# A change to a kernel

A Trainium2 kernel in raw Bass. Each change is traced through the code before it is run; then its result is given, and at the end why.

## The inputs

From the reference program:

~~~python
D_MODEL = 1024
BATCH = 1
SEQ = 1024
DEPTH = 1
DEC_BATCH = 1
DEC_SEQ = 256
PAST_LEN = 128
HEAD_DIM = 64
N_Q_HEADS = 16
N_KV_HEADS = 4
GQA_GROUP = N_Q_HEADS // N_KV_HEADS
ATTN_WIDTH = N_Q_HEADS * HEAD_DIM
KV_WIDTH = N_KV_HEADS * HEAD_DIM
WINDOW = 128
BLOCK = 128
ROPE_THETA = 10000.0
SSM_HEADS = 8
SSM_HEAD_DIM = 64
SSM_INNER = SSM_HEADS * SSM_HEAD_DIM
SSM_GROUPS = 2
SSM_STATE = 128
SSM_CONV = 5
SSM_CHUNK = 128
XBC_WIDTH = SSM_INNER + 2 * SSM_GROUPS * SSM_STATE
DT_WIDTH = 2 * SSM_HEADS
N_MEM = 256
MEM_HEADS = 4
MEM_HEAD_DIM = 128
MEM_WIDTH = MEM_HEADS * MEM_HEAD_DIM
MIX_WIDTH = ATTN_WIDTH + SSM_INNER + MEM_WIDTH
IN_WIDTH = ATTN_WIDTH + 2 * KV_WIDTH + SSM_INNER + XBC_WIDTH + DT_WIDTH + MEM_WIDTH
D_FF = 2816
FFN_CONV = 3
EPS = 1e-6
kernel_name = "hymba_window_ssd_memory_encoder"
~~~

The reference program's inputs, by name, type and shape:

~~~text
x_prompt: float32 [1, 1024, 1024]
x_sample: float32 [1, 256, 1024]
mem_prompt: float32 [1, 256, 1024]
mem_sample: float32 [1, 256, 1024]
norm1_w: float32 [1, 1024]
w_in: float32 [1, 1024, 3600]
q_norm_w: float32 [1, 64]
k_norm_w: float32 [1, 64]
attn_sink: float32 [1, 16]
ssm_conv_w: float32 [1, 5, 1024]
ssm_conv_b: float32 [1, 1024]
ssm_dt_bias: float32 [1, 2, 8]
ssm_A_log: float32 [1, 2, 8]
ssm_D: float32 [1, 8]
ssm_norm_w: float32 [1, 512]
mem_norm_w: float32 [1, 1024]
w_mem_kv: float32 [1, 1024, 1024]
mq_norm_w: float32 [1, 128]
mk_norm_w: float32 [1, 128]
w_out: float32 [1, 2048, 1024]
norm2_w: float32 [1, 1024]
w_ffn_up: float32 [1, 1024, 5632]
ffn_conv_w: float32 [1, 3, 5632]
ffn_conv_b: float32 [1, 5632]
w_ffn_down: float32 [1, 2816, 1024]
~~~

## The kernel

This version passes the check below. Parts that the changes do not touch are left out, as marked.

~~~python
import concourse.bass as bass
from concourse import mybir
from contextlib import ExitStack
import numpy as np
FP32 = mybir.dt.float32
F32R = mybir.dt.float32r
ALU = mybir.AluOpType
ACT = mybir.ActivationFunctionType
AX = mybir.AxisListType
P = 128
D = 1024
KC = D // P
SEQ, DEC = 1024, 256
TP, TS = SEQ // P, DEC // P
NT = TP + TS
TOK = NT * P
NMT = 4
HQ, HKV, DH = 16, 4, 64
# ... lines 19 to 22 left out
NF = F // P
EPS = 1e-6
PW = 512
# ... lines 26 to 33 left out
class Bufs:
# ... lines 35 to 37 left out
    def sb(self, name, shape, dt=FP32):
        return self.ctx.enter_context(self.nc.sbuf_tensor(name, shape, dt))
    def ps(self, name, shape):
        return self.ctx.enter_context(self.nc.psum_tensor(name, shape, FP32))
    def sem(self, name):
        self.own.append(self.held.enter_context(self.nc.semaphore(name)))
        return self.own[-1]
    def sems(self, name, n):
        return [self.sem(f"{name}{i}") for i in range(n)]
# ... lines 47 to 81 left out
def norm_transpose(nc, tag, parts, ident_dram, src):
    tiles = sum(count for _, count, _, _ in parts)
    with ExitStack() as ctx:
        b = Bufs(nc, ctx)
        ident = b.sb(f"{tag}_ident", [P, P])
# ... lines 87 to 89 left out
        junk = b.sb(f"{tag}_junk", [P, 2, D])
# ... lines 91 to 153 left out
        def _(dve):
# ... lines 155 to 160 left out
            def low(t, s, hi, lo, t0):
                dve.wait_ge(hi_done, t + 1)
                cols = ds((t - t0) * P, P)
# ... lines 164 to 197 left out
def projections(nc, hi, lo, memory_tokens, w_in, w_mem, proj, k_twice, mem_proj, xbc_c, acs_rows, small, ident_dram, tri_dram,
                rope_dram, conv_dram, R):
    PIECES, RAW, BANKS = 4, 2, 7
# ... lines 201 to 208 left out
    with ExitStack() as ctx:
        b = Bufs(nc, ctx)
        raw = b.sb("pj_raw", [P, RAW, rows, PW])
# ... lines 212 to 217 left out
        ident = b.sb("pj_ident", [H2, H2])
# ... lines 219 to 230 left out
        w_hi_done, w_split = b.sem("pj_whid"), b.sem("pj_split")
# ... lines 232 to 234 left out
        taps_loaded, zeroed, tapped = b.sem("cv_const"), b.sem("cv_zero"), b.sem("cv_tap")
# ... lines 236 to 634 left out
        def _(act):
# ... lines 636 to 706 left out
            def turned_back(i):
# ... lines 708 to 716 left out
                a.activation(b_tok, b_ps, ACT.Copy).then_inc(S["b"], 1)
# ... lines 718 to 753 left out
        self.ident = b.sb("at_ident", [P, P])
# ... lines 755 to 773 left out
        self.ident = far("me_ident", [P, P])
# ... lines 775 to 786 left out
def attention(nc, proj, early, mem_proj, mem_early, ident_dram, mix_t):
    WIN = 3 * P
    with ExitStack() as ctx:
        b = Bufs(nc, ctx)
        ident, mask, k_two, v_sb, sinkb, q_raw = early.ident, early.mask, early.k_two, early.v, early.sink, early.q_raw
# ... lines 792 to 811 left out
        q_loaded, memory_loaded = b.sems("at_ql", 2), b.sem("me_early")
# ... lines 813 to 838 left out
        def _(pool):
            b.clear_previous(pool)
            g = nc.gpsimd
            def queries(t, s):
                pool.wait_ge(S["qhi"], t + 1)
                g.tensor_tensor(q_two[:, :, 1].bitcast(F32R), q_raw[:, s], q_two[:, :, 0],
                                ALU.subtract).then_inc(S["qlo"], 1)
# ... lines 846 to 854 left out
        def high(act, t, s):
# ... lines 856 to 859 left out
            nc.scalar.activation(q_two[:, :, 0].bitcast(F32R), q_raw[:, s], ACT.Copy).then_inc(S["qhi"], 1)
        def q_evac(act, s, c, n):
            act.wait_ge(S["x"], n)
            nc.scalar.activation(qt[:, s, 4 * c:4 * c + 4], x_ps[:, c % 2], ACT.Copy).then_inc(S["xcopy"], 1)
        @block.scalar
        def _(act):
# ... lines 866 to 872 left out
            def tile(t, s):
# ... lines 874 to 877 left out
                for h in range(HQ):
# ... lines 879 to 882 left out
                    nc.scalar.activation(pr[:, h % 4, 0:w], sm[:, h, 0:w], ACT.Exp, bias=nm[:, s, h:h + 1],
                                         scale=-1.0, accum_out=rowsum[:, s, h:h + 1]).then_inc(S["e"], 1)
# ... lines 885 to 890 left out
            def output_evac(t, c, u):
# ... lines 892 to 894 left out
                nc.scalar.activation(ot[:, 4 * c * P:4 * (c + 1) * P], x_ps[:, c], ACT.Copy).then_inc(S["xcopy"], 1)
                if c == 1:
                    act.wait_ge(S["xcopy"], u)
                    dst = mix_t[t] if isinstance(t, int) else mix_t[ds(t, 1)]
                    act.dma_start(dst[..., 0:KC * P], ot[:, :]).then_inc(stored, 16)
# ... lines 900 to 904 left out
        def _(dve):
# ... lines 906 to 908 left out
            for t in range(NT):
                cols = slice(t * P, (t + 1) * P)
                dve.wait_ge(S["khi"], t + 1)
                v.tensor_tensor(kt_lo[:, :, cols], key_bank(t), kt_hi[:, :, cols].bitcast(FP32),
                                ALU.subtract).then_inc(S["klo"], 1)
# ... lines 914 to 928 left out
            def tile(t, s):
# ... lines 930 to 933 left out
                for h in range(HQ):
# ... lines 935 to 942 left out
                    v.tensor_tensor_reduce(out=sm[:, h, 1:1 + w], in0=s_ps[:, h % 2, 0:w],
                                           in1=mask[:, k0 * P:k0 * P + w],
                                           scale=-(DH ** -0.5), scalar=nsink[:, h:h + 1], op0=ALU.add,
# ... lines 946 to 956 left out
        def _(pe):
# ... lines 958 to 999 left out
            def tile(t, s):
# ... lines 1001 to 1005 left out
                for h in range(HQ):
# ... lines 1007 to 1009 left out
                    cols = slice(c0, c0 + w) if isinstance(c0, int) else ds(c0, w)
# ... lines 1011 to 1035 left out
def memory(nc, proj, early, mix_t, w_out, first):
# ... lines 1037 to 1040 left out
    with ExitStack() as ctx:
        b = Bufs(nc, ctx)
        ident, k_n, v_sb, q_n = early.ident, early.k_n, early.v, early.q_n
# ... lines 1044 to 1061 left out
        q_loaded = b.sems("me_ql", 2)
        w_loaded, mix_loaded = b.sems("wf_rawl", 2), b.sem("wf_mixl")
        w_hi_done, w_split = b.sem("wf_whid"), b.sem("wf_wsplit")
# ... lines 1065 to 1067 left out
        def steps(body, first=0, last=NT):
# ... lines 1069 to 1073 left out
        def _(sp):
            def load(t, s):
# ... lines 1076 to 1078 left out
                if t >= 2:
                    sp.wait_ge(w_split, t - 1)
                sp.dma_start(first.raw[:, s], w_out[t * P:(t + 1) * P, :]).then_inc(w_loaded[s], 16)
                if t in MIX_LOADS:
# ... lines 1083 to 1085 left out
                    sp.dma_start(first.mix[:, :, :], mix_t[n][:, 0:first.CHUNKS * P]).then_inc(mix_loaded, 16)
# ... lines 1087 to 1095 left out
        def _(act):
            a = nc.scalar
            for i in range(2):
                for m in range(2):
                    act.wait_ge(S["kt"], 2 * i + m + 1)
                    k = 2 * i + m
                    a.activation(kt[:, :, k * P:(k + 1) * P], (t_ps[:, 0:2] if m == 0 else t_ps[:, 2:4]
                                 ).rearrange("p a b c -> p (a b) c"), ACT.Copy).then_inc(S["kcopy"], 1)
            def q_copy(t):
# ... lines 1105 to 1107 left out
                a.activation(qt[:, :, :], q_ps[:, :, :], ACT.Copy).then_inc(S["qcopy"], 1)
# ... lines 1109 to 1126 left out
            def mix_high(n):
                act.wait_ge(mix_loaded, 16 * n + 16)
                a.activation(first.m_hi[:, n], first.mix[:, :, :], ACT.Copy).then_inc(m_hi_done, 1)
            def store(t):
# ... lines 1131 to 1133 left out
                a.activation(ot[:, :], ot_ps[:, :, :], ACT.Copy).then_inc(S["otcopy"], 1)
# ... lines 1135 to 1142 left out
        def _(dve):
# ... lines 1144 to 1149 left out
            def scale(t):
# ... lines 1151 to 1176 left out
            def weights(k):
# ... lines 1178 to 1183 left out
                v.tensor_tensor(w_lo, w, w_hi.bitcast(FP32), ALU.subtract).then_inc(w_split, 1)
            def mix_low(n):
                dve.wait_ge(m_hi_done, n + 1)
                v.tensor_tensor(first.m_lo[:, n], first.mix[:, :, :], first.m_hi[:, n].bitcast(FP32),
                                ALU.subtract).then_inc(m_split, 1)
# ... lines 1189 to 1266 left out
def ssm_forward(nc, proj, xbc_c, acs_rows, ident_dram, small, R, mix_t, k_twice, mask_dram, ahead):
    XW = NS * PS
    with ExitStack() as ctx:
        b = Bufs(nc, ctx)
        ident, wn, xc = R["turn_ident"], R["norm_w"], R["xc"]
# ... lines 1272 to 1300 left out
        loaded, z_loaded, rows_loaded = b.sems("sf_l", 2), b.sems("sf_zl", 2), b.sems("sf_rl", 2)
# ... lines 1302 to 1305 left out
        def order(engine, body, reset=None):
# ... lines 1307 to 1405 left out
        def _(pool):
# ... lines 1407 to 1411 left out
            def rstd_of(t, first=False):
                pool.wait_ge(S["sq"], t + 1)
                g.tensor_tensor(mse[:, :], ms[:, :], eps[:, :], ALU.add).then_inc(S["pow"], 1)
# ... lines 1415 to 1430 left out
        def _(act):
# ... lines 1432 to 1439 left out
            def store(t, first=False):
# ... lines 1441 to 1443 left out
                a.activation(ot[:, :], t_ps[:, :, :], ACT.Copy).then_inc(S["tcopy"], 1)
# ... lines 1445 to 1447 left out
            def body(t, s):
# ... lines 1449 to 1453 left out
                a.activation(b_tok[:, :, :], m_ps[:, 0:2], ACT.Copy).then_inc(S["bcopy"], 1)
                a.activation(x_tok[:, :, :], x_ps[:, :, :], ACT.Copy).then_inc(S["xcopy"], 1)
                act.wait_ge(S["acs"], t + 1)
                for d in range(2):
# ... lines 1458 to 1468 left out
                    a.activation(drop[:, d], drop[:, d], ACT.Exp, scale=-1.0).then_inc(S["e"], 1)
# ... lines 1470 to 1477 left out
        def _(dve):
# ... lines 1479 to 1481 left out
            def gate(t, s):
                dve.wait_ge(S["diag"], t + 1)
                dve.wait_ge(S["y"], 2 * t + 2)
                v.tensor_tensor(hp(y[:, s]), hp(y[:, s]), g_ps[:, :, :], ALU.add).then_inc(S["gated"], 1)
# ... lines 1486 to 1494 left out
            def body(t, s):
# ... lines 1496 to 1522 left out
                v.tensor_tensor(y[:, s], y[:, s], yb, ALU.add).then_inc(S["y"], 1)
# ... lines 1524 to 1527 left out
                v.tensor_tensor(state[:, :, :], scaled[:, :, :], s_ps[:, :, :], ALU.add).then_inc(S["h"], 1)
# ... lines 1529 to 1538 left out
            def reset(k):
                if k:
                    dve.wait_ge(S["h"], 2 * TP)
# ... lines 1542 to 1546 left out
class FirstWeights:
    CHUNKS = KC + 2
    REST = TOK - D
    def __init__(self, nc, ctx, h_hi, h_lo):
        b = Bufs(nc, ctx)
        self.h = (h_hi, h_lo)
        self.raw = b.sb("wo_raw", [P, 2, D])
        self.mix = b.sb("wo_mix", [P, self.CHUNKS, P])
        self.m_hi = b.sb("wo_mhi", [P, 2, self.CHUNKS, P], F32R)
        self.m_lo = b.sb("wo_mlo", [P, 2, self.CHUNKS, P], F32R)
    def columns(self, buf, k, c0, n):
        if k < KC:
            return buf[:, k, c0:c0 + n]
        row = (k - KC) * (D // self.REST) + c0 // self.REST
# ... lines 1561 to 1567 stand in the diff
        b = Bufs(nc, ctx)
        w1_hi = b.sb("wo_hi", [P, CHUNKS[1], D], F32R)
        w1_lo = b.sb("wo_lo", [P, CHUNKS[1], D], F32R)
        ident = b.sb("wo_ident", [P, P])
        wt = b.sb("wo_wt", [P, KC])
        xn = b.sb("wo_xn", [P, D])
        ms = b.sb("wo_ms", [P, NT])
        mse = b.sb("wo_mse", [P, NT])
        rstd = b.sb("wo_rstd", [P, NT])
        half_ = b.sb("wo_half", [P, 1])
# ... lines 1578 to 1583 stand in the diff
        const_loaded = b.sem("wo_const")
        w_hi_done, w_split = b.sem("wo_whid"), b.sem("wo_wsplit")
        m_hi_done, m_split = b.sem("wo_mhid"), b.sem("wo_msplit")
        multiplied, added = b.sem("wo_mm"), b.sem("wo_added")
# ... lines 1588 to 1594 stand in the diff
                return x1_prompt[:, ds(t, 1), :]
            return x1_prompt[:, t:t + 1, :] if t < TP else x1_sample[:, t - TP:t - TP + 1, :]
        def turned_tile(t):
            return x1_tile(t).rearrange("p o (k n) -> p (o k) n", n=P)
# ... lines 1599 to 1608 stand in the diff
        def tile_of(buf, t):
            return buf[:, t:t + 1] if isinstance(t, int) else buf[:, ds(t, 1)]
        @block.sync
        def _(sp):
            def chunk(k, s):
                if k >= CHUNKS[0] + 2:
                    sp.wait_ge(w_split, k - CHUNKS[0] - 1)
                rows = slice(k * P, (k + 1) * P)
                sp.dma_start(raw[:, s], w_out[rows, :]).then_inc(w_loaded[s], 16)
            x_v = x_dram.rearrange("(t p) d -> p t d", p=P)
            sp.dma_start(x1_prompt[:, 0:2, :], x_v[:, 0:2, :]).then_inc(x_loaded[0], 16)
            sp.dma_start(x1_prompt[:, 2:TP, :], x_v[:, 2:TP, :]).then_inc(x_loaded[1], 16)
            sp.dma_start(x1_sample[:, :, :], x_v[:, TP:NT, :]).then_inc(x_loaded[1], 16)
            sp.dma_start(ident[:, :], ident_dram).then_inc(const_loaded, 16)
# ... lines 1623 to 1634 stand in the diff
            nc.gpsimd.memset(half_[:, :], -0.5).then_inc(half_set, 1)
            nc.gpsimd.memset(eps[:, :], EPS).then_inc(half_set, 1)
            pool.wait_ge(half_set, 2)
            with pool.Fori(0, NT) as t:
                pool.wait_ge(squared, t + 1)
                nc.gpsimd.tensor_tensor(mse[:, ds(t, 1)], ms[:, ds(t, 1)], eps[:, :],
                                        ALU.add).then_inc(mse_done, 1)
# ... lines 1642 to 1645 left out
        def _(act):
            def high(n, s, count):
                act.wait_ge(mix_loaded, 16 * (n - 2) + 16)
                act.wait_ge(multiplied, n - 1)
                nc.scalar.activation(m_hi[:, s, 0:count], mix[:, 0:count], ACT.Copy).then_inc(m_hi_done, 1)
            def following(n, part, t, s):
                if not (isinstance(n, int) and n == 2):
                    act.wait_ge(m_split, n - 2)
                first, count = (0, CHUNKS[0]) if part == 0 else CHUNKS
                src = mix_t[t] if isinstance(t, int) else mix_t[ds(t, 1)]
                act.dma_start(mix[:, 0:count], src[..., first * P:(first + count) * P]).then_inc(mix_loaded, 16)
# ... lines 1657 to 1671 stand in the diff
            def step(u, s):
                if not (isinstance(u, int) and u == NT - 1):
                    following(NT + u + 1, 1, u + 1, 1 - s)
                if not (isinstance(u, int) and u < 1):
# ... lines 1676 to 1684 stand in the diff
            v = nc.vector
            def split(n, s, w_hi, w_lo):
                w = raw[:, s]
# ... lines 1688 to 1690 left out
                v.tensor_tensor(w_lo, w, w_hi.bitcast(FP32), ALU.subtract).then_inc(w_split, 1)
# ... lines 1692 to 1694 left out
            def low(n, s, part):
                count = CHUNKS[part]
                dve.wait_ge(m_hi_done, n - 1)
                v.tensor_tensor(m_lo[:, s, 0:count], mix[:, 0:count], m_hi[:, s, 0:count].bitcast(FP32),
                                ALU.subtract).then_inc(m_split, 1)
            def add(n, t, s):
                dve.wait_ge(multiplied, n + 1)
                x = x1_tile(t)
                v.tensor_tensor(x, x, bank[:, s], ALU.add).then_inc(added, 1)
            def norm(t):
                dve.wait_ge(rstd_done, t + 1)
# ... lines 1706 to 1716 stand in the diff
            dve.wait_ge(x_loaded[0], 16)
            for s in range(2):
                add(s, s, s)
# ... lines 1720 to 1722 left out
            with dve.Fori(1, CHUNKS[1] // 2) as j:
                for s in range(2):
                    add(2 * j + s, 2 * j + s, s)
                    low(2 * j + s + 2, s, 0)
                    weights_1(2 * j + s, s)
            for t in range(CHUNKS[1], NT):
                add(t, t, t % 2)
                low(t + 2, t % 2, int(t + 2 >= NT))
            dve.wait_ge(added, NT)
            dve.wait_ge(const_loaded, 32)
# ... lines 1733 to 1746 stand in the diff
            def operands(part, s, k, c):
                hi, lo = first.weights(k, c * PW, PW) if part == 0 else \
                    (w1_hi[:, k, c * PW:(c + 1) * PW], w1_lo[:, k, c * PW:(c + 1) * PW])
                return ((m_hi[:, s, k], hi), (m_hi[:, s, k], lo), (m_lo[:, s, k], hi))
            def tile(part, n, s):
# ... lines 1752 to 1754 left out
                last = CHUNKS[part] - 1
                for c in range(2):
                    for k in range(CHUNKS[part]):
                        for i, (l, r) in enumerate(operands(part, s, k, c)):
# ... lines 1759 to 1761 left out
            def turn(t):
# ... lines 1763 to 1765 left out
                for k in range(KC):
                    m = nc.tensor.transpose(xt[:, k], xn[:, k * P:(k + 1) * P], ident[:, :])
# ... lines 1768 to 1770 left out
            pe.wait_ge(w_split, CHUNKS[1])
            pe.wait_ge(const_loaded, 32)
            def step(u, s):
                if not (isinstance(u, int) and u < 2):
                    turn(u - 2)
                tile(1, NT + u, s)
# ... lines 1777 to 1783 stand in the diff
    TA, TB, TSM = slice(0, PW), slice(PW, 2 * PW), slice(SEQ, TOK)
    MID = slice(1, GAP + 1 + DEC)
    A_COLS, B_COLS, S_COLS = slice(1, 1 + PW), slice(1 + PW, 1 + 2 * PW), slice(GAP + 1, GAP + 1 + DEC)
# ... lines 1787 to 1794 stand in the diff
        t_lo = b.sb("ff_tlo", [P, KC, 2, P], F32R)
        taps = b.sb("ff_taps", [P, 2 * NF, 3])
        bias = b.sb("ff_bias", [P, 2 * NF])
        pad_g = b.sb("ff_padg", [P, PAD])
        pad_u = b.sb("ff_padu", [P, PAD])
        gate = b.sb("ff_gate", [P, PAD])
        p1_sb = b.sb("ff_p1", [P, PW])
        u2_sb = b.sb("ff_u2", [P, PW])
        u3_sb = p1_sb
# ... lines 1804 to 1813 stand in the diff
        zeroed, conv_g, conv_u = b.sem("ff_zeroed"), b.sem("ff_convg"), b.sem("ff_convu")
# ... lines 1815 to 1820 stand in the diff
            return turned[:, tiles, k * P:(k + HALF) * P]
        def sum_lo(name):
            tiles, k = S_SLOT[name]
            return s_lo[:, tiles, k:k + HALF, :].rearrange("p t k n -> p t (k n)")
        def sum_hi(name):
            return {"S1": hi[:, 0:HALF, TB], "S2": lo[:, 0:HALF, TB], "S3": s_hi[:, 0], "S4": s_hi[:, 1]}[name]
        def sum_hi_tiles(name):
            return sum_hi(name).rearrange("p k (t n) -> p t k n", n=P)
        def tokens_of(name, part, k):
# ... lines 1830 to 1834 left out
            k0, cols = {"A11": (0, TA), "A12": (HALF, TA), "A22": (HALF, TB)}[name]
            return (hi, lo)[part][:, k0 + k, cols]
        def weights_of(name, part, i, k):
            if name[0] == "T":
                k0, g = {"T1": (0, 0), "T3": (0, 1), "T4": (HALF, 0), "T2": (HALF, 1)}[name]
                return (t_hi, t_lo)[part][:, k0 + k, g]
            k0, g = {"B11": (0, 0), "B21": (HALF, 0), "B22": (HALF, 1)}[name]
            return (b_hi, b_lo)[part][:, i % 2, k0 + k, g]
# ... lines 1843 to 1850 stand in the diff
                sp.wait_ge(t_split, i)
                for g in range(2):
                    sp.dma_start(raw[:, :, g], w_v[:, :, g, i * P:(i + 1) * P]).then_inc(raw_loaded, 16)
            def store(i):
                sp.wait_ge(acted, i + 1)
                sp.dma_start(act_t[i], gate[:, MID]).then_inc(stored, 16)
# ... lines 1857 to 1860 left out
                store(i)
            sp.wait_ge(stored, 16 * NF)
# ... lines 1863 to 1874 stand in the diff
                    act.wait_ge(product["P3"], i - 1)
                    act.wait_ge(product["SU"], i - 1)
                a.activation(b_hi[:, i % 2], raw[:, :, :, :], ACT.Copy).then_inc(b_hi_done, 1)
            def weight_sums_high(i):
                act.wait_ge(t_summed, 4 * i + 4)
# ... lines 1880 to 1888 stand in the diff
                act.wait_ge(product["P1"], i + 1)
                if i >= 1:
                    act.wait_ge(block_done["UB"], i)
                    act.wait_ge(block_done["GB"], i)
                a.activation(p1_sb[:, :], x_ps[:, :], ACT.Copy).then_inc(copied["P1"], 1)
            def copy_u2(i):
# ... lines 1895 to 1897 left out
                a.activation(u2_sb[:, :], x_ps[:, :], ACT.Copy).then_inc(copied["U2"], 1)
            def copy_u3(i):
                act.wait_ge(product["P7"], i + 1)
                act.wait_ge(block_done["GA"], i + 1)
                a.activation(u3_sb[:, :], x_ps[:, :], ACT.Copy).then_inc(copied["U3"], 1)
            def copy_sample_gate(i):
# ... lines 1904 to 1906 left out
                a.activation(pad_g[:, S_COLS], v_ps[:, 0:DEC], ACT.Copy).then_inc(copied["SG"], 1)
            def copy_sample_up(i):
                act.wait_ge(product["SU"], i + 1)
                if i >= 1:
                    act.wait_ge(conv_u, 3 * i)
                a.activation(pad_u[:, S_COLS], v_ps[:, DEC:2 * DEC], ACT.Copy).then_inc(copied["SU"], 1)
# ... lines 1913 to 1928 stand in the diff
            weight_sums_high(1)
            silu(0)
            for i in range(1, NF):
# ... lines 1932 to 1940 left out
                copy_sample_up(i)
        @block.vector
        def _(dve):
# ... lines 1944 to 1957 stand in the diff
                dve.wait_ge(t_summed, 4 * i + 1)
                v.tensor_tensor(w22, w22, w11, ALU.subtract).then_inc(t_summed, 1)
                dve.wait_ge(t_summed, 4 * i + 3)
# ... lines 1961 to 1977 stand in the diff
            def gate_a(i):
                dve.wait_ge(product["P2"], i + 1)
                dve.wait_ge(copied["P1"], i + 1)
                v.tensor_tensor(pad_g[:, A_COLS], p1_sb[:, :], y_ps[:, :], ALU.add).then_inc(block_done["GA"], 1)
            def gate_b(i):
                dve.wait_ge(product["P4"], i + 1)
                dve.wait_ge(copied["U3"], i + 1)
                v.tensor_tensor(pad_g[:, B_COLS], u3_sb[:, :], w_ps[:, :], ALU.add).then_inc(block_done["GB"], 1)
            def up_b(i):
                dve.wait_ge(product["P5"], i + 1)
                dve.wait_ge(copied["U3"], i + 1)
                v.tensor_tensor(pad_u[:, B_COLS], u3_sb[:, :], z_ps[:, :], ALU.add).then_inc(block_done["UB"], 1)
            def up_a(i):
                dve.wait_ge(product["P3"], i + 1)
                dve.wait_ge(copied["U2"], i + 1)
                v.tensor_tensor(pad_u[:, A_COLS], u2_sb[:, :], z_ps[:, :], ALU.add).then_inc(block_done["UA"], 1)
            def conv(i, k, c, src, dst, done):
# ... lines 1995 to 1999 left out
                cols = (None, slice(0, GAP + DEC), slice(2, GAP + 2 + DEC))[k]
# ... lines 2001 to 2010 left out
            def conv_up(i, k):
# ... lines 2012 to 2015 left out
                conv(i, k, NF + i, pad_u, up[:, MID], conv_u)
# ... lines 2017 to 2020 left out
            def finish(i):
                up_a(i)
# ... lines 2023 to 2040 stand in the diff
            weights_low(1)
            weight_sums(1)
# ... lines 2043 to 2060 left out
        def _(pe):
# ... lines 2062 to 2084 left out
            def p6(i):
                pe.wait_ge(t_split, i + 1)
                pe.wait_ge(copied["P1"], i + 1)
                if i == 0:
                    pe.wait_ge(s_split, 1)
                multiply("P6", x_ps[:, :], i, "T2", "S2", False)
            def p7(i):
                pe.wait_ge(copied["U2"], i + 1)
                if i == 0:
                    pe.wait_ge(s_split, 2)
# ... lines 2095 to 2100 left out
            def p5(i):
                if i >= 1:
                    pe.wait_ge(block_done["UA"], i)
                if i == 0:
                    pe.wait_ge(s_split, 3)
                multiply("P5", z_ps[:, :], i, "T1", "S1", True)
            def p3(i):
                pe.wait_ge(block_done["UB"], i + 1)
                if i == 0:
                    pe.wait_ge(s_split, 4)
# ... lines 2111 to 2139 left out
def ffn_down(nc, act_t, w_down, x1_dram, out):
    HF = NF // 2
    RAWS, RING = 4, 3
    TA, TB, TSM = slice(0, PW), slice(PW, 2 * PW), slice(SEQ + 1, SEQ + 1 + DEC)
    ORDER = (("P1", HF), ("S", NF), ("P5", HF), ("P6", HF), ("P2", HF), ("P7", HF), ("P3", HF), ("P4", HF))
    with ExitStack() as ctx:
# ... lines 2146 to 2148 left out
        raw = b.sb("fd_raw", [P, RAWS, 2, PW])
# ... lines 2150 to 2157 left out
        loaded = b.sems("fd_l", RAWS)
        x1_loaded = b.sems("fd_x1l", 2)
# ... lines 2160 to 2170 left out
        def loads(n):
# ... lines 2172 to 2179 left out
            if name == "S":
                cols = slice(PW, D) if k < HF else slice(0, D)
# ... lines 2182 to 2216 left out
        def out_block(name):
            rows, cols = {"P2": (0, 0), "P3": (0, 1), "P4": (1, 0), "P7": (1, 1)}[name]
# ... lines 2219 to 2231 left out
        def _(sp):
# ... lines 2233 to 2237 left out
            def load_x1(name):
# ... lines 2239 to 2243 left out
                sp.dma_start(as_sample(dst) if name == "S" else dst, block_of(x1_dram, name)).then_inc(done, 16)
# ... lines 2245 to 2281 left out
        def _(act):
            a = nc.scalar
            def high(n):
# ... lines 2285 to 2289 left out
                for dst, src in zip(split_places(c_hi, n), operands(n)):
                    a.activation(dst, src, ACT.Copy).then_inc(hi_done, 1)
            def keep_p5():
                for t in range(4):
                    act.wait_ge(product["P5"], t + 1)
                    a.activation(p5[:, t], y_ps[:, t], ACT.Copy).then_inc(taken["P5"], 1)
# ... lines 2296 to 2300 left out
        def _(dve):
            v = nc.vector
            def add(n):
# ... lines 2304 to 2313 left out
            def take(name):
# ... lines 2315 to 2326 left out
                for t in range(4):
# ... lines 2328 to 2332 left out
                    v.tensor_tensor(dst, src, bank[:, t], ALU.add).then_inc(taken[name], 1)
            def residual(buf, name, done, after):
# ... lines 2335 to 2337 left out
                for t in range(4):
                    v.tensor_tensor(buf[:, t], buf[:, t], block_[:, t], ALU.add).then_inc(done, 1)
# ... lines 2340 to 2354 left out
        def _(pe):
# ... lines 2356 to 2358 left out
            def step(n):
# ... lines 2360 to 2364 left out
                for t in range(4):
                    if first and FREED_BY[name] is not None:
                        pe.wait_ge(taken[FREED_BY[name]], t + 1)
                    if name == "S":
                        rows, cols = slice((t // 2) * P, (t // 2 + 1) * P), slice(PW * (1 + t % 2), PW * (2 + t % 2))
                    else:
                        rows, cols = slice(t * P, (t + 1) * P), slice(PW, 2 * PW)
# ... lines 2372 to 2381 left out
def encoder(nc, tokens, w_in, w_mem, w_out, w_up, w_down, norm_w, norm2_t, small, ident, masks, rope, tri,
            conv_w, conv_b, ssm_conv, out, scratch):
    proj, mem_proj, xbc_c, mix_t = scratch
    k_twice = nc.dram_tensor("scratch_k_twice", (TOK, 2 * HKV * DH), FP32, kind="Internal").ap()
    acs_rows = nc.dram_tensor("scratch_acs_rows", (NT, 2 * NS * P), FP32, kind="Internal").ap()
    with ExitStack() as ctx:
        b = Bufs(nc, ctx)
        R = {k: b.sb(f"ss_{k}", [P, NT, 2 * NS]) for k in ("dt", "acs", "e_acs", "e_tot", "dec", "a")}
        R["tri"] = b.sb("ss_tri", [P, 2, P])
        with FarEnd(nc, [("mem_hi", [P, KC, NMT * P], F32R), ("mem_lo", [P, KC, NMT * P], F32R)]) as memory_tokens:
            with nc.sbuf_tensor("act_hi", [P, KC, TOK], F32R) as hi, \
                    nc.sbuf_tensor("act_lo", [P, KC, TOK], F32R) as lo:
# ... lines 2394 to 2401 left out
        attention(nc, proj, ahead, mem_proj, mem_early, ident, mix_t)
    x1_dram = nc.dram_tensor("scratch_x1", (TOK, D), FP32, kind="Internal").ap()
    act_t = nc.dram_tensor("scratch_act", (NF, P, TOK + 1), FP32, kind="Internal").ap()
    with nc.sbuf_tensor("h_hi", [P, KC, TOK], F32R) as hi, nc.sbuf_tensor("h_lo", [P, KC, TOK], F32R) as lo:
        with ExitStack() as ctx:
            first = FirstWeights(nc, ctx, hi, lo)
            memory(nc, proj, mem_early, mix_t, w_out, first)
            mem_held.close()
            held = ExitStack()
# ... lines 2411 to 2420 stand in the diff
    q, k = np.arange(P)[:, None], np.arange(3 * P)[None] - P
    band = np.abs(k - q) <= 128
    return np.array([np.where(band & (t * P + k >= 0) & (t * P + k < n * P), 0, NEG)
                     for n in (TP, TS) for t in range(n)], np.float32)
def rope_tables():
# ... lines 2426 to 2429 left out
    return tab.reshape(2, TP, P, DH).transpose(2, 0, 1, 3).astype(np.float32)
# ... lines 2431 to 2433 left out
def kernel(**inputs):
# ... lines 2435 to 2459 left out
    scratch = [nc.dram_tensor(f"scratch_{n}", s, FP32, kind="Internal").ap() for n, s in (
# ... lines 2461 to 2467 left out
~~~

## The check

Each version is built for the chip and then run in the instruction-level simulator with its race detector on. The run must end, and the outputs must be finite and agree with the reference within bounds. A version can fail by a data race, a semaphore race, a deadlock, NaN or inf, wrong values, a read of memory that it has not written, or a refusal by the build. The simulator fills memory that was never written with NaN and refuses most reads of bytes that still belong to an earlier tile.

## Change 1, to the kernel above

~~~diff
--- before.py
+++ after.py
@@ -1561,7 +1561,7 @@
         return buf[:, row:row + n // self.REST, D:TOK]
     def weights(self, k, c0=0, n=D):
         return [self.columns(buf, k, c0, n) for buf in self.h]
-def out_projection(nc, w_out, first, mix_t, x_dram, x1_prompt, x1_sample, x1_dram, norm_wt, ident_dram, h_hi, h_lo):
+def out_projection(nc, w_out, first, mix_t, x_dram, x1_prompt, x1_sample, x1_dram, norm_wt, w_up, ident_dram, h_hi, h_lo):
     CHUNKS = (KC + 2, KC - 2)
     raw, mix, m_hi, m_lo = first.raw, first.mix, first.m_hi, first.m_lo
     with ExitStack() as ctx:
@@ -1578,6 +1578,7 @@
         eps = b.sb("wo_eps", [P, 1])
         bank = b.ps("wo_bank", [P, 2, 2, PW])
         xt = b.ps("wo_xt", [P, KC, P])
+        junk = b.ps("wo_junk", [P, D])
         x_loaded = b.sems("wo_xl", 2)
         w_loaded = b.sems("wo_rawl", 2)
         mix_loaded = b.sem("wo_mixl")
@@ -1588,7 +1589,8 @@
         half_set, squared, mse_done, rstd_done = (b.sem(f"wo_{n}") for n in ("hs", "sq", "mses", "rs"))
         normed, transposed, scaled = b.sem("wo_xns"), b.sem("wo_tr"), b.sem("wo_scaled")
         h_hi_done, h_lo_done = b.sem("wo_hhi"), b.sem("wo_hlo")
-        x1_stored = b.sem("wo_x1st")
+        x1_stored, up_loaded = b.sem("wo_x1st"), b.sem("wo_up")
+        s_summed, s_high = b.sem("wo_ssum"), b.sem("wo_shigh")
         block = b.block()
         def x1_tile(t):
             if not isinstance(t, int):
@@ -1599,10 +1601,10 @@
         def second_part(engine, body):
             for u in range(2):
                 body(u, u)
-            with engine.Fori(1, NT // 2 - 1) as j:
+            with engine.Fori(1, 3) as j:
                 for s in range(2):
                     body(2 * j + s, s)
-            for u in (NT - 2, NT - 1):
+            for u in range(6, NT):
                 body(u, u % 2)
         def cols(t):
             return slice(t * P, (t + 1) * P) if isinstance(t, int) else ds(t * P, P)
@@ -1623,12 +1625,18 @@
             sp.dma_start(wt[:, :], norm_wt).then_inc(const_loaded, 16)
             for k in range(CHUNKS[0], 2 * KC):
                 chunk(k, k % 2)
+            sp.wait_ge(w_split, CHUNKS[1])
+            first_up = raw.rearrange("p s (a g n) -> p (s a) g n", g=2, n=P)
+            w_v = w_up.rearrange("(k p) (g n) -> p k g n", p=P, g=2)
+            for g in range(2):
+                sp.dma_start(first_up[:, :, g], w_v[:, :, g, 0:P]).then_inc(up_loaded, 16)
             for t in range(NT):
                 sp.wait_ge(added, NT + t + 1)
                 if t > 0:
                     sp.wait_ge(x1_stored, 16 * t)
                 sp.dma_start(x1_dram[t * P:(t + 1) * P, :], x1_tile(t)).then_inc(x1_stored, 16)
             sp.wait_ge(x1_stored, 16 * NT)
+            sp.wait_ge(up_loaded, 32)
         @block.gpsimd
         def _(pool):
             b.clear_previous(pool)
@@ -1657,15 +1665,18 @@
                 high(n, s, count)
             def square(t):
                 act.wait_ge(added, NT + t + 1)
-                if isinstance(t, int) and t == 0:
-                    act.wait_ge(w_split, CHUNKS[1])
-                else:
+                if not (isinstance(t, int) and t == 0):
                     act.wait_ge(squared, t)
-                nc.scalar.activation(raw[:, 0], x1_tile(t), ACT.Square, scale=D ** -0.5,
+                nc.scalar.activation(junk[:, :].unsqueeze(1), x1_tile(t), ACT.Square, scale=D ** -0.5,
                                      accum_out=ms[:, ds(t, 1)]).then_inc(squared, 1)
             def norm_high(t):
                 act.wait_ge(scaled, t + 1)
                 nc.scalar.activation(h_hi[:, :, cols(t)], turned_tile(t), ACT.Copy).then_inc(h_hi_done, 1)
+            def sums_high(t):
+                act.wait_ge(s_summed, 4 * t + 4)
+                for place, tile, k in ((h_hi, t + TP // 2, KC // 2), (h_lo, t, 0)):
+                    nc.scalar.activation(place[:, 0:KC // 2, cols(t + TP // 2)], turned_tile(tile)[:, k:k + KC // 2],
+                                         ACT.Copy).then_inc(s_high, 1)
             for n in range(2, NT):
                 following(n, 0, n, n % 2)
             following(NT, 1, 0, 0)
@@ -1676,9 +1687,12 @@
                     square(u - 1)
                 if not (isinstance(u, int) and u < 2):
                     norm_high(u - 2)
+                if isinstance(u, int) and u >= 7:
+                    sums_high(u - 7)
             second_part(act, step)
             square(NT - 1)
             norm_high(NT - 2)
+            sums_high(TP // 2 - 1)
             norm_high(NT - 1)
         @block.vector
         def _(dve):
@@ -1706,11 +1720,23 @@
                 if not (isinstance(t, int) and t == 0):
                     dve.wait_ge(transposed, t)
                 v.tensor_scalar(xn[:, :], x1_tile(t), rstd[:, ds(t, 1)], None, ALU.mult).then_inc(normed, 1)
-            def turned(t):
+            def token_sum(t, n):
+                first, second = (turned_tile(t + i) for i in (0, TP // 2))
+                a11, a12, a21, a22 = (a[:, k:k + KC // 2] for a in (first, second) for k in (0, KC // 2))
+                out, x, y, op = ((a22, a21, a22, ALU.add), (a21, a11, a21, ALU.subtract),
+                                 (a11, a22, a11, ALU.subtract), (a12, a12, a11, ALU.subtract))[n]
+                if n == 0:
+                    dve.wait_ge(h_lo_done, t + TP // 2 + 1)
+                if n >= 2:
+                    dve.wait_ge(s_summed, 4 * t + n - 1 + (n == 3))
+                v.tensor_tensor(out, x, y, op).then_inc(s_summed, 1)
+            def turned(t, between=None):
                 dve.wait_ge(transposed, t + 1)
                 dve.wait_ge(x1_stored, 16 * t + 16)
                 v.tensor_tensor(turned_tile(t), xt[:, :, :],
                                 bc(wt[:, :].unsqueeze(2), [P, KC, P]), ALU.mult).then_inc(scaled, 1)
+                if between is not None:
+                    between()
                 dve.wait_ge(h_hi_done, t + 1)
                 v.tensor_tensor(h_lo[:, :, cols(t)], turned_tile(t),
                                 h_hi[:, :, cols(t)].bitcast(FP32), ALU.subtract).then_inc(h_lo_done, 1)
@@ -1733,14 +1759,25 @@
             def step(u, s):
                 if not (isinstance(u, int) and u in (0, NT - 1)):
                     low(NT + u + 1, 1 - s, 1)
+                summing = isinstance(u, int) and u >= 7
+                def rest_of_sums():
+                    for n in (2, 3):
+                        token_sum(u - 7, n)
+                if summing:
+                    for n in range(2):
+                        token_sum(u - 7, n)
                 if not (isinstance(u, int) and u < 1):
                     norm(u - 1)
                 if not (isinstance(u, int) and u < 2):
-                    turned(u - 2)
+                    turned(u - 2, rest_of_sums if summing else None)
+                if isinstance(u, int) and u == NT - 1:
+                    for n in range(2):
+                        token_sum(TP // 2 - 1, n)
                 add(NT + u, u, s)
             second_part(dve, step)
-            turned(NT - 2)
+            turned(NT - 2, lambda: token_sum(TP // 2 - 1, 2))
             norm(NT - 1)
+            token_sum(TP // 2 - 1, 3)
             turned(NT - 1)
         @block.tensor
         def _(pe):
@@ -1777,7 +1814,7 @@
             second_part(pe, step)
             turn(NT - 2)
             turn(NT - 1)
-def ffn_up(nc, hi, lo, turned, w_up, conv_w, conv_b, act_t):
+def ffn_up(nc, hi, lo, turned, first_up, w_up, conv_w, conv_b, act_t):
     GAP = SEQ + 1
     PAD = TOK + 3
     HALF = KC // 2
@@ -1787,8 +1824,8 @@
     with ExitStack() as ctx:
         b = Bufs(nc, ctx)
         s_lo = ctx.enter_context(nc.sbuf_tensor("ff_slo", [P, TP, KC, P], F32R, side="right"))
+        raw = b.sb("ff_raw", [P, KC, 2, P])
         s_hi = b.sb("ff_shi", [P, 2, HALF, PW], F32R)
-        raw = b.sb("ff_raw", [P, KC, 2, P])
         b_hi = b.sb("ff_bhi", [P, 2, KC, 2, P], F32R)
         b_lo = b.sb("ff_blo", [P, 2, KC, 2, P], F32R)
         t_hi = b.sb("ff_thi", [P, KC, 2, P], F32R)
@@ -1804,10 +1841,9 @@
         up = b.ps("ff_up", [P, 3 * PW])
         x_ps, y_ps, w_ps, z_ps, v_ps = (b.ps(f"ff_{n}ps", [P, PW]) for n in "xywzv")
         const_loaded, raw_loaded = b.sem("ff_const"), b.sem("ff_rawl")
-        first_loaded = b.sems("ff_fl", 2)
         b_hi_done, b_split = b.sem("ff_bhid"), b.sem("ff_bsplit")
         t_summed, t_hi_done, t_split = b.sem("ff_tsum"), b.sem("ff_thid"), b.sem("ff_tsplit")
-        s_summed, s_hi_done, s_split = b.sem("ff_ssum"), b.sem("ff_shid"), b.sem("ff_ssplit")
+        s_hi_done, s_split = b.sem("ff_shid"), b.sem("ff_ssplit")
         product = {n: b.sem(f"ff_{n}") for n in ("P1", "P2", "P3", "P4", "P5", "P6", "P7", "SG", "SU")}
         copied = {n: b.sem(f"ff_c{n}") for n in ("P1", "U2", "U3", "SG", "SU")}
         block_done = {n: b.sem(f"ff_d{n}") for n in ("GA", "GB", "UA", "UB")}
@@ -1815,6 +1851,8 @@
         gated, acted, stored = b.sem("ff_gated"), b.sem("ff_acted"), b.sem("ff_stored")
         block = b.block()
         w_v = w_up.rearrange("(k p) (g n) -> p k g n", p=P, g=2)
+        def raw_of_step(i):
+            return first_up if i == 0 else raw[:, :, :, :]
         S_SLOT = {"S1": (slice(4, 8), 4), "S2": (slice(0, 4), 0), "S3": (slice(4, 8), 0), "S4": (slice(0, 4), 4)}
         def sum_slot(name):
             tiles, k = S_SLOT[name]
@@ -1843,8 +1881,6 @@
         TERMS = ((0, 0), (0, 1), (1, 0))
         @block.sync
         def _(sp):
-            for g in range(2):
-                sp.dma_start(raw[:, :, g], w_v[:, :, g, 0:P]).then_inc(first_loaded[g], 16)
             sp.dma_start(taps[:, :, :], conv_w).then_inc(const_loaded, 16)
             sp.dma_start(bias[:, :], conv_b).then_inc(const_loaded, 16)
             def load(i):
@@ -1863,12 +1899,14 @@
         @block.gpsimd
         def _(pool):
             b.clear_previous(pool)
+            for pad in (pad_g, pad_u):
+                for c in (0, GAP, PAD - 1):
+                    nc.gpsimd.memset(pad[:, c:c + 1], 0.0).then_inc(zeroed, 1)
         @block.scalar
         def _(act):
             a = nc.scalar
             def first_weights_high(g):
-                act.wait_ge(first_loaded[g], 16)
-                a.activation(b_hi[:, 0, :, g], raw[:, :, g], ACT.Copy).then_inc(b_hi_done, 1)
+                a.activation(b_hi[:, 0, :, g], first_up[:, :, g], ACT.Copy).then_inc(b_hi_done, 1)
             def weights_high(i):
                 act.wait_ge(raw_loaded, 32 * i)
                 if i >= 2:
@@ -1880,9 +1918,8 @@
                 if i >= 1:
                     act.wait_ge(product["P5"], i)
                     act.wait_ge(product["P4"], i)
-                a.activation(t_hi[:, :, :, :], raw[:, :, :, :], ACT.Copy).then_inc(t_hi_done, 1)
-            def token_sums_high(n, name):
-                act.wait_ge(s_summed, 4)
+                a.activation(t_hi[:, :, :, :], raw_of_step(i), ACT.Copy).then_inc(t_hi_done, 1)
+            def token_sums_high(name):
                 a.activation(sum_hi_tiles(name), sum_slot(name).rearrange("p t (k n) -> p t k n", n=P), ACT.Copy
                              ).then_inc(s_hi_done, 1)
             def copy_p1(i):
@@ -1913,16 +1950,15 @@
             def silu(i):
                 act.wait_ge(conv_g, 3 * i + 3)
                 a.activation(gate[:, MID], gate[:, MID], ACT.Silu).then_inc(gated, 1)
-            act.wait_ge(zeroed, 2)
             for g in range(2):
                 first_weights_high(g)
+            act.wait_ge(zeroed, 6)
             copy_p1(0)
             weight_sums_high(0)
             copy_sample_gate(0)
-            for n, name in enumerate(("S2", "S3", "S1", "S4")):
-                token_sums_high(n, name)
-                if n == 0:
-                    copy_sample_up(0)
+            for name in ("S3", "S4"):
+                token_sums_high(name)
+            copy_sample_up(0)
             copy_u2(0)
             copy_u3(0)
             weights_high(1)
@@ -1944,14 +1980,14 @@
             v = nc.vector
             def first_weights_low(g):
                 dve.wait_ge(b_hi_done, g + 1)
-                v.tensor_tensor(b_lo[:, 0, :, g], raw[:, :, g], b_hi[:, 0, :, g].bitcast(FP32), ALU.subtract
+                v.tensor_tensor(b_lo[:, 0, :, g], first_up[:, :, g], b_hi[:, 0, :, g].bitcast(FP32), ALU.subtract
                                 ).then_inc(b_split, 1)
             def weights_low(i):
                 dve.wait_ge(b_hi_done, i + 2)
                 v.tensor_tensor(b_lo[:, i % 2], raw[:, :, :, :], b_hi[:, i % 2].bitcast(FP32), ALU.subtract
                                 ).then_inc(b_split, 1)
             def weight_sums(i):
-                w11, w12, w21, w22 = raw[:, 0:HALF, 0], raw[:, 0:HALF, 1], raw[:, HALF:KC, 0], raw[:, HALF:KC, 1]
+                w11, w12, w21, w22 = (raw_of_step(i)[:, k:k + HALF, g] for k in (0, HALF) for g in range(2))
                 dve.wait_ge(b_split, i + 2)
                 v.tensor_tensor(w11, w12, w11, ALU.subtract).then_inc(t_summed, 1)
                 v.tensor_tensor(w12, w22, w12, ALU.subtract).then_inc(t_summed, 1)
@@ -1961,17 +1997,11 @@
                 v.tensor_tensor(w21, w21, w22, ALU.subtract).then_inc(t_summed, 1)
             def weight_sums_low(i):
                 dve.wait_ge(t_hi_done, i + 1)
-                v.tensor_tensor(t_lo[:, :, :, :], raw[:, :, :, :], t_hi[:, :, :, :].bitcast(FP32), ALU.subtract
+                v.tensor_tensor(t_lo[:, :, :, :], raw_of_step(i), t_hi[:, :, :, :].bitcast(FP32), ALU.subtract
                                 ).then_inc(t_split, 1)
-            def token_sum(n):
-                a11, a12, a21, a22 = (sum_slot(x) for x in ("S2", "S4", "S3", "S1"))
-                out, x, y, op = ((a22, a21, a22, ALU.add), (a21, a11, a21, ALU.subtract),
-                                 (a11, a22, a11, ALU.subtract), (a12, a12, a11, ALU.subtract))[n]
-                if n >= 2:
-                    dve.wait_ge(s_summed, {2: 1, 3: 3}[n])
-                v.tensor_tensor(out, x, y, op).then_inc(s_summed, 1)
-            def token_sum_low(n, name):
-                dve.wait_ge(s_hi_done, n + 1)
+            def token_sum_low(name):
+                if name in ("S3", "S4"):
+                    dve.wait_ge(s_hi_done, 1 if name == "S3" else 2)
                 v.tensor_tensor(sum_lo(name).rearrange("p t (k n) -> p t k n", n=P),
                                 sum_slot(name).rearrange("p t (k n) -> p t k n", n=P),
                                 sum_hi_tiles(name).bitcast(FP32), ALU.subtract).then_inc(s_split, 1)
@@ -2023,18 +2053,15 @@
                 for k in range(3):
                     conv_up(i, k)
                 multiply(i)
-            v.memset(pad_g[:, :], 0.0).then_inc(zeroed, 1)
-            v.memset(pad_u[:, :], 0.0).then_inc(zeroed, 1)
             for g in range(2):
                 first_weights_low(g)
             weight_sums(0)
-            token_sum(0)
+            token_sum_low("S2")
             weight_sums_low(0)
-            for n in range(1, 4):
-                token_sum(n)
+            token_sum_low("S3")
+            token_sum_low("S1")
             gate_a(0)
-            for n, name in enumerate(("S2", "S3", "S1", "S4")):
-                token_sum_low(n, name)
+            token_sum_low("S4")
             dve.wait_ge(const_loaded, 32)
             gate_b(0)
             up_b(0)
@@ -2411,10 +2438,11 @@
             x1_prompt, x1_sample = (held.enter_context(nc.sbuf_tensor(n, [P, tiles, D], FP32, side="right"))
                                     for n, tiles in (("x1_prompt", TP), ("x1_sample", TS)))
             out_projection(nc, w_out, first, mix_t, tokens[0:TOK, :], x1_prompt, x1_sample, x1_dram, norm2_t,
-                           ident, hi, lo)
+                           w_up, ident, hi, lo)
         turned = x1_prompt[:, :, :]
+        first_up = first.raw[:, :, :].rearrange("p s (a g n) -> p (s a) g n", g=2, n=P)
         held.close()
-        ffn_up(nc, hi, lo, turned, w_up, conv_w, conv_b, act_t)
+        ffn_up(nc, hi, lo, turned, first_up, w_up, conv_w, conv_b, act_t)
     ffn_down(nc, act_t, w_down, x1_dram, out)
     Bufs.clear_last(nc)
 def window_masks():
~~~

### Trace

1. Hunks in order.
   - `out_projection` gains `w_up`, PSUM `wo_junk` [P, D], and semaphores `up_loaded`, `s_summed`, `s_high`.
   - `second_part` now loops j = 1, 2 and unrolls u = 6..9.
   - Sync loads the first `w_up` block into `raw`.
   - `square` writes `junk` and drops its `w_split` wait.
   - `sums_high` (ACT) and `token_sum` (DVE) move in from `ffn_up`; `turned` gains `between`.
   - `ffn_up` reads `first_up`, allocates `ff_raw` first, drops `first_loaded` and `s_summed`, moves six pad memsets to Pool, and reorders the token lows.
   - `encoder` passes the new arguments.

2. PSUM size. `wo_bank` is 2·2·512·4 = 8192 B, `wo_xt` 8·128·4 = 4096 B, `wo_junk` 4096 B. The total is 16384 B, exactly the eight banks. `junk[:, :].unsqueeze(1)` is [P,1,1024] fp32, matching `x1_tile(t)`. The Trainium skill lets ScalarE write 4-byte dtypes to PSUM. Only ACT touches these two banks, and successive squares are separated by `act.wait_ge(squared, t)`.

3. Does the `w_up` DMA overwrite weights still being read? CHUNKS = (10, 6). Sync waits `w_split` 6, and `split` increments after `w_lo` reads both `raw` and `w_hi`, so `w_hi` has also finished. `square` no longer writes `raw`, so its removed wait protected nothing that remains. Chunk loads 10..15 precede the split increments they feed. The view has s stride 1024 and a stride 256, so (s a) merges into k = 0..7: [P,8,2,128]. Two DMAs give 32, matched by `sp.wait_ge(up_loaded, 32)`. `raw.rearrange` is called on a tensor rather than a slice; that form is documented.

4. Loop coverage. u = 0,1, then 2..5, then 6..9 makes ten steps on each of the three engines. A symbolic u reaches at most 5, so the `isinstance` tests for u ≥ 7 see only integers. Sample tiles 8 and 9 are reached by integers.

5. DVE sums by hand. Step 7: `token_sum(0,0)` waits `h_lo_done` 5, from `turned(4)` in step 6. Then (0,1), `norm(6)`, `turned(5)` with (0,2) and (0,3) between. Step 8 needs 6, from `turned(5)`. Step 9 does t = 2, needing 7; `turned(7)` finishes (2,2),(2,3), then (3,0) needs 8, just produced. The tail does (3,2) inside `turned(8)`, `norm(9)`, then (3,3). Increments therefore arrive in groups of four. n = 2 waits 4t+1, covering a22; n = 3 waits 4t+3, covering the new a11.

6. Deadlock between ACT and DVE? Step 7 on ACT: `square(6)`, `norm_high(5)` needs `scaled` 6, which DVE emits before `between()`; then `sums_high(0)` needs `s_summed` 4, also emitted before DVE's `h_hi_done` 6 wait. Tail: `square(9)` needs `added` 20, from DVE step 9. `norm_high(8)` needs `scaled` 9. `sums_high(3)` needs 16, emitted after `norm(9)`, which depends on `square(9)`, already issued. `norm_high(9)` then follows `turned(9)`'s scale. Each wait has an earlier producer.

7. Are in-place sums clobbering live data? `turned(t+4)` waited `x1_stored` for that tile before writing it, so the DRAM store is finished. ACT read the tile before `h_hi_done`, and DVE's low read finished by `h_lo_done` t+5. `sums_high` overwrites h_hi and h_lo, k 0..3, cols(t+4): `s_summed` 4t+4 follows that same `h_lo_done`, so the old contents are used up. `ffn_up` reads hi/lo only as A11, A12, A22 and the sample columns, besides the sums, so the lost A21 is not wanted.

8. Mapping. S1 is tiles 4:8 at k 4, high part in `hi[:, 0:HALF, TB]`: `(h_hi, t + TP // 2, KC // 2)` matches. S2 is tiles 0:4 at k 0, in `lo`: `(h_lo, t, 0)` matches. a11, a12, a21, a22 come out as S2, S4, S3, S1, the removed assignment. Arithmetic is unchanged.

9. Does `first_up` survive? `wo_raw` is the first buffer after `h_lo`, 8192 B; after `ctx` closes, `ff_raw` is the first left buffer, again 8192 B, so the same bytes should be reserved. The only writes to them are step 0's own sums and `load(1)`, behind `sp.wait_ge(t_split, i)`, after step 0's last read. `turned` is likewise an access pattern kept past `held.close()`, and its data already reaches `ffn_up` in the passing kernel. The load itself completed in the previous block.

10. Pads. A_COLS is 1..512, B_COLS 513..1024, S_COLS 1026..1281; PAD = 1283. The gaps are 0, 1025, 1282, exactly those memset, for both pads: six increments. DVE has no direct wait on Pool, so is its conv read ordered? ACT waits `zeroed` 6 before `copy_p1(0)`, and `gate_a(0)` waits `copied["P1"]`; convs follow on DVE. That chain orders the read. The conv's own waits on the blocks are left out.

11. Token lows. ACT does S3 then S4, giving `s_hi_done` 1 and 2, as DVE waits. DVE order S2, S3, S1, S4 fits PE's `s_split` 1 for S2 and 3 for S1. S2 and S1 highs are from the earlier block. A new dependence: S3 low before `gate_a` waits ACT past `copy_sample_gate(0)`. Could product SG wait for `gate_a`? In the former order S2 high came after that copy, and `p6` needs S2 low, so SG precedes `p6`; no printed PE line makes i = 0 wait on GA before that. The exact PE order is left out. `weight_sums_low(0)` waits only for `copy_p1` and `weight_sums_high`, which are earlier on ACT.

12. Weighing. No fault is found on printed lines. The riskiest access is the read of `first_up` after its buffer was released, closed by `ff_raw` being placed first and by `sp.wait_ge(up_loaded, 32)`; next is the borrowed Pool ordering, closed by `act.wait_ge(zeroed, 6)` before `copy_p1(0)`. The forecast is that the version will pass.

Verdict before the run: it passes the check (chance of passing: 85 in 100).

### Result

The version passed the check. It also gave the right result on a Trainium2 chip.

## Why change 1 passed

A near version read memory that it had not written, or went out of bounds:

~~~text
RuntimeError: Attempt to read data for sbuf tensor ff_raw (id: 120) accessed memory that's potentially conflicting with
  - wo_raw (line 39, 
~~~

From that version to this one (the hunks that bear on the fault; 4 others are left out):

~~~diff
--- before.py
+++ after.py
@@ -1852,4 +1852,6 @@
         block = b.block()
         w_v = w_up.rearrange("(k p) (g n) -> p k g n", p=P, g=2)
+        def raw_of_step(i):
+            return first_up if i == 0 else raw[:, :, :, :]
         S_SLOT = {"S1": (slice(4, 8), 4), "S2": (slice(0, 4), 0), "S3": (slice(4, 8), 0), "S4": (slice(0, 4), 4)}
         def sum_slot(name):
@@ -1905,5 +1907,5 @@
             a = nc.scalar
             def first_weights_high(g):
-                a.activation(b_hi[:, 0, :, g], raw[:, :, g], ACT.Copy).then_inc(b_hi_done, 1)
+                a.activation(b_hi[:, 0, :, g], first_up[:, :, g], ACT.Copy).then_inc(b_hi_done, 1)
             def weights_high(i):
                 act.wait_ge(raw_loaded, 32 * i)
@@ -1996,5 +1998,5 @@
             def weight_sums_low(i):
                 dve.wait_ge(t_hi_done, i + 1)
-                v.tensor_tensor(t_lo[:, :, :, :], raw[:, :, :, :], t_hi[:, :, :, :].bitcast(FP32), ALU.subtract
+                v.tensor_tensor(t_lo[:, :, :, :], raw_of_step(i), t_hi[:, :, :, :].bitcast(FP32), ALU.subtract
                                 ).then_inc(t_split, 1)
             def token_sum_low(name):
@@ -2439,6 +2441,7 @@
                            w_up, ident, hi, lo)
         turned = x1_prompt[:, :, :]
+        first_up = first.raw[:, :, :].rearrange("p s (a g n) -> p (s a) g n", g=2, n=P)
         held.close()
-        ffn_up(nc, hi, lo, turned, w_up, conv_w, conv_b, act_t)
+        ffn_up(nc, hi, lo, turned, first_up, w_up, conv_w, conv_b, act_t)
     ffn_down(nc, act_t, w_down, x1_dram, out)
     Bufs.clear_last(nc)
~~~

The likeliest place to break is step 0 of `ffn_up`. Its weights are loaded into `wo_raw` by `out_projection`, which ends behind `sp.wait_ge(up_loaded, 32)`, and are read after that buffer is released.

This version saves `first_up = first.raw[:, :, :].rearrange(...)` before `held.close()`. `first_weights_high` reads `first_up[:, :, g]`, and `raw_of_step` gives `first_up` when `i == 0`. So the first reads use the name under which the bytes were written.

The near version read `raw[:, :, g]` there. The message refuses a read of `ff_raw` that conflicts with `wo_raw`: the two overlap, and nothing had been written as `ff_raw`. The pair of tensors is named; that `first_weights_high` is the refused read is likely, being the earliest. The deciding rule comes from the check and the message: a read through a new tensor is in most cases refused on bytes that still belong to an earlier tile.

Overlap alone does not protect the data. `ff_raw`, 8 · 2 · 128 · 4 = 8192 bytes, matches `wo_raw`, 2 · 1024 · 4 = 8192 bytes, and is the first left-side allocation, so no other buffer takes those bytes. The reload waits `t_split`, which `weight_sums_low` raises after its read of `raw_of_step(i)`.

Whether the near version would give right values on a chip is not run.

The trace in hindsight. Step 9 decided it: it picked the read of `first_up` after release and showed who writes those bytes. It did not say that reading the same bytes as `ff_raw` would be refused, so the naming rule is missing from its reasons.

One statement there is false: "The only writes to them are step 0's own sums and `load(1)`". Later loads and `weight_sums(1)` onward also write those bytes, all after step 0's last read. Step 1's "moves six pad memsets to Pool" is inexact: two memsets of the whole pads on the Vector engine were replaced by six one-column memsets on Pool.

Steps 10 and 11 rested on left-out conv waits and PE order. The pass shows no race and no deadlock there in the simulated run; the chip run separately gave the right result. The message confirms the overlap that step 9 could only expect.

To carry over. When a load is moved ahead into a buffer that is released before its reader runs, check that the first reads use a view of the tensor that was written, and that the new tensor over those bytes is read only after its own reload.
